# Scheduling of the PSUM partial-sum copies on the Scalar engine in the first feed-forward's early phase

A Trainium2 kernel in raw Bass, reviewed for correctness before it was run.

## The reference

~~~python
import math
import jax, jax.numpy as jnp
from jax import lax
import numpy as np
D_MODEL = 2048
BATCH = 1
SEQ = 256
DEPTH = 1
CHUNK = 64
EPS = 1e-6
N_MOD = 9
D_FF = 5632
SSD_D_INNER = 2048
SSD_HEAD_DIM = 64
SSD_HEADS = SSD_D_INNER // SSD_HEAD_DIM
SSD_GROUPS = 8
SSD_STATE = 128
SSD_CONV = 4
SSD_XBC = SSD_D_INNER + 2 * SSD_GROUPS * SSD_STATE
ATT_HEADS = 16
ATT_KV_HEADS = 4
ATT_HEAD_DIM = 128
ATT_WIDTH = ATT_HEADS * ATT_HEAD_DIM
ATT_KV_WIDTH = ATT_KV_HEADS * ATT_HEAD_DIM
IDX_HEADS = 16
IDX_HEAD_DIM = 64
TOPK_MAX = 256
Q_BLOCK = 128
ALIBI_MAX_BIAS = 8.0
N_BRANCH = 2
IN_SPLITS = (SSD_D_INNER, SSD_XBC, SSD_HEADS, ATT_WIDTH, ATT_KV_WIDTH, ATT_KV_WIDTH,
             IDX_HEADS * IDX_HEAD_DIM, IDX_HEAD_DIM, IDX_HEADS, N_BRANCH * D_MODEL)
D_IN_PROJ = sum(IN_SPLITS)
kernel_name = 'hybrid_ssd_dsa_macaron_block'
def _rms(x, w):
    xf = x.astype(jnp.float32)
    y = xf * lax.rsqrt(jnp.mean(xf * xf, axis=-1, keepdims=True) + EPS)
    return (y * w.astype(jnp.float32)).astype(x.dtype)
def _modulate(x, shift, scale):
    return x * (1 + scale[:, None, :]) + shift[:, None, :]
def _swiglu(x, w1, w3, w2):
    return (jax.nn.silu(x @ w1) * (x @ w3)) @ w2
def _split_cols(u):
    outs, off = [], 0
    for n in IN_SPLITS:
        outs.append(u[..., off:off + n])
        off += n
    return outs
def _causal_dwconv(x, w, b):
    k, ch = w.shape
    y = lax.conv_general_dilated(x, w[:, None, :].astype(x.dtype), window_strides=(1,),
                                 padding=[(k - 1, 0)], dimension_numbers=('NWC', 'WIO', 'NWC'),
                                 feature_group_count=ch)
    return y + b
def _ssd_scan(xdt, dta, bm, cm):
    b, L, G, R, P = xdt.shape
    N = bm.shape[-1]
    nc = L // CHUNK
    def to_chunks(a):
        return jnp.moveaxis(a.reshape(b, nc, CHUNK, *a.shape[2:]), 1, 0)
    causal = jnp.tril(jnp.ones((CHUNK, CHUNK), bool))[None, :, :, None, None]
    def step(state, inp):
        xc, ac, bc, cc = inp
        acum = jnp.cumsum(ac, axis=1)
        seg = acum[:, :, None] - acum[:, None, :]
        decay = jnp.exp(jnp.where(causal, seg, -jnp.inf))
        cb = jnp.einsum('btgn,bsgn->btsg', cc, bc)
        y_diag = jnp.einsum('btsg,btsgr,bsgrp->btgrp', cb, decay, xc)
        y_off = jnp.einsum('btgn,bgrpn,btgr->btgrp', cc, state, jnp.exp(acum))
        a_last = acum[:, -1]
        w_s = jnp.exp(a_last[:, None] - acum)
        new_state = state * jnp.exp(a_last)[..., None, None] + jnp.einsum(
            'bsgn,bsgr,bsgrp->bgrpn', bc, w_s, xc)
        return new_state.astype(jnp.float32), (y_diag + y_off).astype(jnp.float32)
    state0 = jnp.zeros((b, G, R, P, N), jnp.float32)
    xs = (to_chunks(xdt), to_chunks(dta), to_chunks(bm), to_chunks(cm))
    _, ys = lax.scan(step, state0, xs)
    return jnp.moveaxis(ys, 0, 1).reshape(b, L, G, R, P).astype(xdt.dtype)
def _ssd_branch(z, xbc, dt_raw, conv_w, conv_b, dt_bias, a_log, d_skip, norm_w):
    b, L, _ = z.shape
    R = SSD_HEADS // SSD_GROUPS
    xbc = jax.nn.silu(_causal_dwconv(xbc, conv_w, conv_b))
    xs = xbc[..., :SSD_D_INNER].reshape(b, L, SSD_GROUPS, R, SSD_HEAD_DIM)
    bm = xbc[..., SSD_D_INNER:SSD_D_INNER + SSD_GROUPS * SSD_STATE].reshape(b, L, SSD_GROUPS, SSD_STATE)
    cm = xbc[..., SSD_D_INNER + SSD_GROUPS * SSD_STATE:].reshape(b, L, SSD_GROUPS, SSD_STATE)
    dt = jax.nn.softplus((dt_raw + dt_bias).astype(jnp.float32)).reshape(b, L, SSD_GROUPS, R)
    a = -jnp.exp(a_log.astype(jnp.float32)).reshape(SSD_GROUPS, R)
    y = _ssd_scan(xs * dt[..., None].astype(xs.dtype), dt * a, bm, cm)
    y = y + d_skip.reshape(SSD_GROUPS, R)[:, :, None] * xs
    y = y.reshape(b, L, SSD_D_INNER) * jax.nn.silu(z)
    y = _rms(y.reshape(b, L, SSD_GROUPS, SSD_D_INNER // SSD_GROUPS),
             norm_w.reshape(SSD_GROUPS, SSD_D_INNER // SSD_GROUPS))
    return y.reshape(b, L, SSD_D_INNER)
def _alibi_slopes():
    h = jnp.arange(1, ATT_HEADS + 1, dtype=jnp.float32)
    return jnp.exp2(-ALIBI_MAX_BIAS * h / ATT_HEADS)
def _dsa_branch(q, k, v, q_idx, k_idx, w_idx, positions, q_norm_w, k_norm_w):
    b, L, _ = q.shape
    rq = ATT_HEADS // ATT_KV_HEADS
    top_k = min(TOPK_MAX, L // 4)
    q = _rms(q.reshape(b, L, ATT_HEADS, ATT_HEAD_DIM), q_norm_w).reshape(b, L, ATT_KV_HEADS, rq, ATT_HEAD_DIM)
    k = _rms(k.reshape(b, L, ATT_KV_HEADS, ATT_HEAD_DIM), k_norm_w)
    v = v.reshape(b, L, ATT_KV_HEADS, ATT_HEAD_DIM)
    q_idx = q_idx.reshape(b, L, IDX_HEADS, IDX_HEAD_DIM)
    key_chunk = positions // CHUNK
    slopes = _alibi_slopes().reshape(ATT_KV_HEADS, rq)
    idx_scale = (IDX_HEAD_DIM * IDX_HEADS) ** -0.5
    att_scale = ATT_HEAD_DIM ** -0.5
    nblk = L // Q_BLOCK
    gather = jax.vmap(lambda arr, ix: arr[ix])
    def blocks(a):
        return jnp.moveaxis(a.reshape(b, nblk, Q_BLOCK, *a.shape[2:]), 1, 0)
    def one_block(inp):
        qb, qib, wb, pb = inp
        qchunk = pb // CHUNK
        rel = jax.nn.relu(jnp.einsum('bthd,bsd->bths', qib, k_idx))
        score = jnp.einsum('bths,bth->bts', rel, wb).astype(jnp.float32) * idx_scale
        admissible = key_chunk[:, None, :] <= qchunk[:, :, None]
        score = jnp.where(admissible, score, -jnp.inf)
        _, sel = lax.top_k(score, top_k)
        k_sel = gather(k, sel)
        v_sel = gather(v, sel)
        p_sel = gather(positions, sel)
        valid = (p_sel // CHUNK) <= qchunk[..., None]
        dist = jnp.abs(pb[..., None] - p_sel).astype(jnp.float32)
        logits = jnp.einsum('btgrd,btkgd->btgrk', qb, k_sel).astype(jnp.float32) * att_scale
        logits = logits - slopes[None, None, :, :, None] * dist[:, :, None, None, :]
        logits = jnp.where(valid[:, :, None, None, :], logits, -jnp.inf)
        probs = jax.nn.softmax(logits, axis=-1).astype(v.dtype)
        return jnp.einsum('btgrk,btkgd->btgrd', probs, v_sel)
    out = lax.map(one_block, (blocks(q), blocks(q_idx), blocks(w_idx), blocks(positions)))
    return jnp.moveaxis(out, 0, 1).reshape(b, L, ATT_WIDTH)
def _mixer(hn, positions, w_in, conv_w, conv_b, dt_bias, a_log, d_skip, ssd_norm,
           q_norm_w, k_norm_w, w_br_ssd, w_br_att, w_out):
    b, L, _ = hn.shape
    u = hn @ w_in
    z, xbc, dt_raw, q, k, v, q_idx, k_idx, w_idx, gate_logits = _split_cols(u)
    y_ssd = _ssd_branch(z, xbc, dt_raw, conv_w, conv_b, dt_bias, a_log, d_skip, ssd_norm)
    y_att = _dsa_branch(q, k, v, q_idx, k_idx, w_idx, positions, q_norm_w, k_norm_w)
    g = jax.nn.sigmoid(gate_logits).reshape(b, L, N_BRANCH, D_MODEL)
    merged = g[:, :, 0] * (y_ssd @ w_br_ssd) + g[:, :, 1] * (y_att @ w_br_att)
    return merged @ w_out
def setup_inputs(seed: int = 0) -> dict:
    key = jax.random.key(seed)
    ks = jax.random.split(key, 32)
    f32 = jnp.float32
    def nrm(k, shape, fan_in, gain=1.0):
        return jax.random.normal(k, shape, f32) * (gain * fan_in ** -0.5)
    def gain(k, shape):
        return 1.0 + 0.02 * jax.random.normal(k, shape, f32)
    x = jax.random.normal(ks[0], (BATCH, SEQ, D_MODEL), f32)
    c = jax.random.normal(ks[1], (BATCH, D_MODEL), f32)
    start = jax.random.randint(ks[2], (BATCH, 1), 0, 8, jnp.int32) * CHUNK
    positions = (start + jnp.arange(SEQ, dtype=jnp.int32)[None, :]).astype(jnp.int32)
    dt0 = jnp.exp(jax.random.uniform(ks[3], (DEPTH, SSD_HEADS), f32, math.log(1e-3), math.log(1e-1)))
    return {
        'x': x,
        'c': c,
        'positions': positions,
        'w_ada': nrm(ks[4], (DEPTH, D_MODEL, N_MOD * D_MODEL), D_MODEL, 0.5),
        'b_ada': 0.01 * jax.random.normal(ks[5], (DEPTH, N_MOD * D_MODEL), f32),
        'norm_ffn1': gain(ks[6], (DEPTH, D_MODEL)),
        'ffn1_w1': nrm(ks[7], (DEPTH, D_MODEL, D_FF), D_MODEL),
        'ffn1_w3': nrm(ks[8], (DEPTH, D_MODEL, D_FF), D_MODEL),
        'ffn1_w2': nrm(ks[9], (DEPTH, D_FF, D_MODEL), D_FF),
        'norm_mix': gain(ks[10], (DEPTH, D_MODEL)),
        'w_in': nrm(ks[11], (DEPTH, D_MODEL, D_IN_PROJ), D_MODEL),
        'ssd_conv_w': nrm(ks[12], (DEPTH, SSD_CONV, SSD_XBC), SSD_CONV),
        'ssd_conv_b': 0.01 * jax.random.normal(ks[13], (DEPTH, SSD_XBC), f32),
        'ssd_dt_bias': dt0 + jnp.log(-jnp.expm1(-dt0)),
        'ssd_a_log': jnp.log(jax.random.uniform(ks[14], (DEPTH, SSD_HEADS), f32, 1.0, 16.0)),
        'ssd_d': gain(ks[15], (DEPTH, SSD_HEADS)),
        'ssd_norm': gain(ks[16], (DEPTH, SSD_D_INNER)),
        'q_norm': gain(ks[17], (DEPTH, ATT_HEAD_DIM)),
        'k_norm': gain(ks[18], (DEPTH, ATT_HEAD_DIM)),
        'w_br_ssd': nrm(ks[19], (DEPTH, SSD_D_INNER, D_MODEL), SSD_D_INNER),
        'w_br_att': nrm(ks[20], (DEPTH, ATT_WIDTH, D_MODEL), ATT_WIDTH),
        'w_out': nrm(ks[21], (DEPTH, D_MODEL, D_MODEL), D_MODEL),
        'norm_ffn2': gain(ks[22], (DEPTH, D_MODEL)),
        'ffn2_w1': nrm(ks[23], (DEPTH, D_MODEL, D_FF), D_MODEL),
        'ffn2_w3': nrm(ks[24], (DEPTH, D_MODEL, D_FF), D_MODEL),
        'ffn2_w2': nrm(ks[25], (DEPTH, D_FF, D_MODEL), D_FF),
    }
def reference(x, c, positions, w_ada, b_ada, norm_ffn1, ffn1_w1, ffn1_w3, ffn1_w2, norm_mix, w_in,
              ssd_conv_w, ssd_conv_b, ssd_dt_bias, ssd_a_log, ssd_d, ssd_norm, q_norm, k_norm,
              w_br_ssd, w_br_att, w_out, norm_ffn2, ffn2_w1, ffn2_w3, ffn2_w2):
    h = x
    c_act = jax.nn.silu(c)
    for l in range(DEPTH):
        mod = c_act @ w_ada[l] + b_ada[l]
        sh1, sc1, g1, sh2, sc2, g2, sh3, sc3, g3 = jnp.split(mod, N_MOD, axis=-1)
        hn = _modulate(_rms(h, norm_ffn1[l]), sh1, sc1)
        h = h + 0.5 * g1[:, None, :] * _swiglu(hn, ffn1_w1[l], ffn1_w3[l], ffn1_w2[l])
        hn = _modulate(_rms(h, norm_mix[l]), sh2, sc2)
        h = h + g2[:, None, :] * _mixer(hn, positions, w_in[l], ssd_conv_w[l], ssd_conv_b[l],
                                        ssd_dt_bias[l], ssd_a_log[l], ssd_d[l], ssd_norm[l],
                                        q_norm[l], k_norm[l], w_br_ssd[l], w_br_att[l], w_out[l])
        hn = _modulate(_rms(h, norm_ffn2[l]), sh3, sc3)
        h = h + 0.5 * g3[:, None, :] * _swiglu(hn, ffn2_w1[l], ffn2_w3[l], ffn2_w2[l])
    return h
_drawn_inputs = setup_inputs
def setup_inputs(seed=0):
    import zlib
    import numpy as np
    out = dict(_drawn_inputs(seed))
    spreads = {}
    factors = {'b_ada': 4.66,
     'norm_ffn1': 8.0,
     'norm_mix': 4.638,
     'ssd_conv_b': 64.0,
     'ssd_d': 64.0,
     'ssd_norm': 64.0,
     'q_norm': 23.807,
     'k_norm': 24.474,
     'norm_ffn2': 22.068}
    for name, (base, spread) in spreads.items():
        noise = np.random.default_rng([zlib.crc32(name.encode()), seed]).standard_normal(out[name].shape)
        drawn = base * np.exp(spread * noise) if base else spread * noise
        out[name] = __import__('jax').numpy.asarray(drawn.astype(out[name].dtype))
    for name, factor in factors.items():
        out[name] = (out[name] * factor).astype(out[name].dtype)
    return out
~~~

## The kernel before

This version passed the check below.

Parts that the change does not touch are left out, as marked.

~~~python
from contextlib import ExitStack
import numpy as np
import concourse.bass as bass
from concourse import mybir
F32 = mybir.dt.float32
F32R = mybir.dt.float32r
I32 = mybir.dt.int32
ALU = mybir.AluOpType
ACT = mybir.ActivationFunctionType
AX = mybir.AxisListType
P = 128
T = 256
HALF = T // P
D = 2048
KT = D // P
FF = 5632
NB = 512
FBLK = FF // NB
QB = D // NB
UNIT = 2 * NB
UPB = KT // 2
RAW = 4
SPLIT = 4
LAG = 3
WIDE = T + 32
SHIFT = slice(T, T + 2)
EPS = 1e-6
CHUNK = 64
N_MOD = 9
ADA_COLS = 1024
ADA_RING = 4
ADA_DEEP = 8
ADA_AHEAD = 6
FEWER_FROM = 18
N_ADA = N_MOD * D // ADA_COLS
ADA_FIRST = 4
ADA_SHARE = (1, 4, 7)
N_SHARE = len(ADA_SHARE)
ADA_PEELED = (2, 2)
ADA_TRIP = 2
FOLD = 32
FOLD_COLS = 256
LOOP_FROM = (4, 2)
BLOCKED_FROM = (4, 1)
BLOCKED = tuple(FBLK - 1 - o for o in BLOCKED_FROM)
BANDS = P // 32
TRIPS = tuple((FBLK - 1 - o) // 2 - 1 for o in LOOP_FROM)
ADA_MIX = ADA_FIRST + ADA_PEELED[0] + ADA_TRIP * (TRIPS[0] + 1)
ADA_MIXED = 1
ADA_MERGE = ADA_MIX + ADA_MIXED
ADA_FFN2 = ADA_MERGE + QB - 1
SSD_H = 32
GROUPS = 8
# ... lines 54 to 65 left out
HEADS = 16
KVH = 4
HD = 128
IDX_H = 16
TOPK = min(256, T // 4)
NEG = -1.0e30
TAKEN = -3.0e38
MASKED = 1.0e30
# ... lines 74 to 87 left out
def build(nc, x, c, positions, w_ada, b_ada, norm_ffn1, ffn1_w1, ffn1_w3, ffn1_w2, norm_mix, w_in,
# ... lines 89 to 99 left out
    KB = 1024
    raw = place("raw", region(RAW * UNIT * 4), [RAW, UNIT])
    w_hi = place("w_hi", region(SPLIT * UNIT * 4), [SPLIT, UNIT], F32R)
    w_lo = place("w_lo", region(SPLIT * UNIT * 4), [SPLIT, UNIT], F32R)
    xT = place("xT", region(2 * KT * T * 4), [2, KT, T], F32R)
    xT_hi, xT_lo = xT[:, 0], xT[:, 1]
# ... lines 106 to 190 left out
    PADW = T + 4
# ... lines 192 to 234 left out
    gate_dram = nc.dram_tensor("gate_rows", (3, KT, P), F32).ap()
    act_dram = nc.dram_tensor("act_bands", (P, BANDS, UNIT // BANDS), F32).ap()
    xs_dram = nc.dram_tensor("xs_bands", (P, BANDS, UNIT // BANDS), F32).ap()
    y_dram = nc.dram_tensor("y_bands", (P, BANDS, P), F32).ap()
    cum_dram = nc.dram_tensor("cum_rows", (SSD_H, T), F32).ap()
    h_dram = nc.dram_tensor("h_spill", (P, HALF, D), F32).ap()
    psum = ctx.enter_context(nc.psum_tensor("psum", [P, 8, NB], F32))
    def sem(name):
        return ctx.enter_context(nc.semaphore(name))
# ... lines 244 to 382 left out
    FFN_UNITS = FBLK * 3 * UPB
    WBLOCKS = ([("b", i, B0 + i * NB) for i in range(2)] + [("c", i, C0 + i * NB) for i in range(2)]
# ... lines 385 to 387 left out
    NW = len(WBLOCKS)
    MIX = FFN_UNITS
    FRONT = MIX + 2 * UPB
    FRONT_COLS = SSD_H + G0 - KI0
    FRONT_KT = KT // 2
    FRONT_UNITS = range(FRONT, FRONT + 2)
    FRONT_END = FRONT + 2
    start = [MIX, MIX + UPB] + [FRONT_END + UPB * b for b in range(NW - 2)]
    PLAIN_BANKS = (0, 1, 6, 7)
    WIDE_BANKS = ((0, 6), (4, 2))
# ... lines 398 to 400 left out
    MBODY = 5 * UPB
    M2 = M1 + (QB - 2) * MBODY
    MEND = M1 + (QB - 1) * MBODY
    kind = [w[0] for w in WBLOCKS]
    at_block = {k: kind.index(k) for k in ("b", "c", "xs", "z", "qi", "k", "v", "q")}
    ssd_start = [start[at_block["z"] + 1 + g] for g in range(GROUPS)]
    index_slot = [start[at_block["k"]] + 1 + 2 * j for j in range(8)]
    ROUNDS_AT = (3, 4, 6, 7, 9, 10, 12, 13)
    assert len(ROUNDS_AT) == TOPK // 8
    CUM_AT = FRONT_END + 2 * UPB
# ... lines 411 to 413 left out
    Y_ADDS = [0, (FBLK - 1 + QB - 1) * QB]
    Y_MIX = (FBLK - 1) * QB
    ffn_w = [(ffn1_w1[0], ffn1_w3[0], ffn1_w2[0]), (ffn2_w1[0], ffn2_w3[0], ffn2_w2[0])]
    ffn_norm_col = [16, 48]
    FIRST = 3 * UPB
    FIRST_BANK = (0, 2, 6)
    SET_TILES = ((0, 4), (4, 4), (8, 4), (12, 4))
    SET_START = (0, 16, 32, 48, 64)
    SETS = len(SET_TILES)
    PIECES = SET_START[-1]
    LATE = (43, 16)
    def some(w, block, units):
        return [(w, block, u) for u in units]
    EARLY = (some("w3", 1, (0, 1)) + some("w1", 0, (0,)) + some("w1", 2, (0, 1)) + some("w1", 0, (1,))
# ... lines 428 to 440 left out
    RESIDENT = {("w1", 0): 0, ("w3", 0): 2, ("w1", 1): 6}
    KEPT = [("w3", 1), ("w1", 2), ("w3", 2), ("w1", 3), ("w3", 3), ("w1", 4)]
    KEPT_TO = [at_unit["w3", 1, 1], at_unit["w1", 2, 1], at_unit["w3", 2, 1], at_unit["w1", 3, 1],
               at_unit["w3", 3, 3], at_unit["w1", 4, 3]]
    ADDED = [(0, at_unit["w3", 1, 5], 4), (1, at_unit["w1", 2, 5], 4), (0, at_unit["w3", 1, 7], 4),
             (1, at_unit["w1", 2, 7], 0), (2, at_unit["w3", 2, 7], 2), (3, at_unit["w1", 3, 7], 0),
             (4, at_unit["w3", 3, 7], 2), (5, at_unit["w1", 4, 7], 0)]
    SUM_AT = {at_unit["w1", 1, 0]: 1, at_unit["w1", 1, 2]: 2, at_unit["w1", 1, 4]: 3}
    SUM_LAST = at_unit["w1", 1, 4]
    TURN_AT = [at_unit["w3", 1, 6], at_unit["w1", 2, 6], at_unit["w1", 3, 5], at_unit["w1", 4, 6]]
    TURN_BANK = [0, 6, 4, 4]
    SPLIT_AFTER = (15, 16, 17, 18, 20, 21, 22, 23, 25, 26, 27, 28, 31, 32, 33, 34, 35, 36, 37, 38, 39, 41, 42, 43, 44,
                   46, 47, 48, 49, 50, 51, 52, 53, 54, 55, 57, 58, 59, 60, 62, 63)
    SCALE_AFTER = (15, 32, 48)
    ROWS_AFTER = (16, 17, 33, 34, 49, 50)
    FIRST_UNITS_AFTER = (10, 12, 14, 15)
    FOLD_AT = {20: (0, 0), 24: (0, 1), 28: (0, 2), 32: (0, 3), 39: (1, 0), 41: (1, 1), 43: (1, 2), 45: (1, 3)}
    FOLD_LAST = {39: range(4)}
    GATE_BANK = (2, 2, 2)
# ... lines 460 to 487 left out
    MOVED_AT = 8
    MERGED_AT = 12
    BLOCK = 3 * UPB
    SECOND = 2 * UPB
    PEELED = (len(EARLY), FIRST + SECOND + BLOCK)
    BODY = 2 * BLOCK
    CLOSING = [(9, 0), (9, 1), (10, 0), (10, 1), (9, 2), (10, 2), (9, 3), (10, 3)]
    CLOSING_BANK = (6, 4, 6, 4)
    PIECES_OUT = ((0, 0, NB, 4), (1, 0, NB // 2, 5), (1, NB // 2, NB // 2, 0))
    MIX_CLOSING = [(o - FBLK + QB, q) for o, q in CLOSING]
# ... lines 498 to 573 left out
    def ada_unit_after(where, w):
# ... lines 575 to 580 left out
        else:
            at = [1 + i * 7 // 4 for i in range(KT)]
        return at.index(w) if w in at else None
    def light(w):
        return w % UPB not in ((3, 4, 5) if w <= 5 * UPB else (0, 6, 7)) if w < 9 * UPB else w == 9 * UPB + 1 or w % UPB in (0, 3, 5, 6)
    MIXED_STEPS = [(ADA_MIX + i, k, None) if k < KT else (ADA_MIX + i, None, k - KT)
                   for i in range(ADA_MIXED) for k in range(KT + ADA_COLS // FOLD_COLS)]
    MIXED_AT = dict(zip([w for w in range(UPB + 6, 16 * UPB) if light(w)][::2], MIXED_STEPS))
# ... lines 589 to 593 left out
    BATCHES = ((ADA_FIRST, ADA_MIX), (ADA_MIX, ADA_FFN2), (ADA_FFN2, N_ADA))
# ... lines 595 to 600 left out
    SECOND_BANKS = (2, 0, 2, 4)
# ... lines 602 to 757 left out
                if near in ADA_SHARE:
                    pool.wait_ge(ada_taken, ada_shared(near + 1))
                else:
                    pool.wait_ge(ada_used, ada_own(near + 1))
            sources = first_sources_of(m)
            for r, source in enumerate(sources):
                size = ADA_COLS // len(sources)
                dst = ada_row(slot)[:, r * size:(r + 1) * size].rearrange("p (c n) -> p c n", c=2)
                pool.dma_start(dst, source).then_inc(first_in[slot], 16)
        def move_merged(b):
            pool.wait_ge(merged_blocked, b + 1)
            pool.dma_start(act_dram, mrg_blk[:]).then_inc(merged_stored, 16)
            pool.wait_ge(merged_stored, 16 * (b + 1))
            for to in range(BANDS):
                pool.dma_start(mT_raw[32 * to:32 * (to + 1)],
                               act_dram[:, to, :].rearrange("(b c) n -> c b n", b=BANDS)).then_inc(merged_moved, 16)
        def bands_to(dst, src, moved):
            for to in range(BANDS):
                pool.dma_start(dst[32 * to:32 * (to + 1)], src[:, to, :].rearrange("(b c) n -> c b n", b=BANDS)).then_inc(moved, 16)
        def move_act(o):
            i = moves_before(o)
            pool.wait_ge(act_blocked, i + 1)
            pool.dma_start(act_dram, act_blk[:]).then_inc(act_stored, 16)
            pool.wait_ge(act_stored, 16 * (i + 1))
            for to in range(BANDS):
                pool.dma_start(aT_raw[32 * to:32 * (to + 1)],
                               act_dram[:, to, :].rearrange("(b c) n -> c b n", b=BANDS)).then_inc(act_moved, 16)
        for m in range(ADA_DEEP + 2):
            load_first(m)
        pool.wait_ge(sums_ready, 1)
        inverse_root(rstd[:], rbase[:], row_sums[:], D, rstd_ready)
        for m in range(ADA_DEEP + 2, PIECES):
            load_first(m)
        pool.wait_ge(xn_turned, UPB)
        nc.gpsimd.memset(y[:], 0.0).then_inc(y_zero, 1)
        for o in range(BLOCKED_FROM[0], FBLK - 1):
            move_act(o)
        gate(0)
        norm(1)
        pool.wait_ge(squares, 2 * QB)
        nc.gpsimd.memset(padded[:, :, :, 0:3], 0.0).then_inc(pads, 1)
        for n in range(MIX, M1):
            for b in range(NW):
                if kind[b] == "xs" and n == end[b] + 10:
                    i = WBLOCKS[b][1]
                    pool.wait_ge(xs_blocked, i + 1)
                    pool.dma_start(xs_dram, xs_blk[:]).then_inc(xs_stored, 16)
                    pool.wait_ge(xs_stored, 16 * (i + 1))
                    bands_to(xs_raw, xs_dram, xs_moved)
            for g in range(GROUPS):
                if n == ssd_start[g] + 9:
                    pool.wait_ge(y_squares, g + 1)
                    inverse_root(y_rstd[:], y_base[:], y_sum[:], T, y_rstd_ready)
                if n == ssd_start[g] + 10:
                    pool.wait_ge(y_blocked, g + 1)
                    pool.dma_start(y_dram, y_blk).then_inc(y_stored, 16)
                if n == ssd_start[g] + 12:
                    pool.wait_ge(y_stored, 16 * (g + 1))
                    bands_to(y_raw_t, y_dram, y_moved)
            for i, b in enumerate([at_block["k"]] + [at_block["q"] + j for j in range(4)]):
                if n == end[b] + 3:
                    pool.wait_ge(head_sums, i + 1)
                    inverse_root(h_rstd[:], h_base[:], h_sum[:], HD, head_rstd)
        for b in range(QB - 1):
            move_merged(b)
        gate(1)
        norm(2)
        pool.wait_ge(squares, 3 * QB)
        nc.gpsimd.memset(y[:], 0.0).then_inc(y_zero, 1)
        for o in range(FBLK + BLOCKED_FROM[1], 2 * FBLK - 1):
            move_act(o)
        gate(2)
    @block.scalar
    def _(act):
        done = [0]
        def rows(dst, src):
            act.dma_start(dst, src).then_inc(rows_in, 16)
        act.dma_start(c_row[0:KT, :], c[0].rearrange("(r n) -> r n", n=P)).then_inc(c_in, 16)
        act.wait_ge(cols_ready, 1)
        nc.scalar.activation(cact[:], vecT[:, 0:KT], ACT.Silu).then_inc(cact_ready, 1)
        row = 0
        for v, count in ((c, 16), (norm_ffn1, 16), (norm_mix, 16), (norm_ffn2, 16), (ssd_norm, 16),
                         (ssd_conv_b, 32), (q_norm, 1), (k_norm, 1)):
            rows(vecs[row:row + count, :], v[0].rearrange("(r n) -> r n", n=P))
            row += count
        rows(convs[:], ssd_conv_w[0].rearrange("j (r n) -> (j r) n", n=P))
        rows(badas[:, 0, :], b_ada[0][0:P * P].rearrange("(r n) -> r n", n=P))
        rows(badas[0:16, 1, :], b_ada[0][P * P:].rearrange("(r n) -> r n", n=P))
        def cast_units(upto):
            while done[0] < upto:
                cast(At(done[0]))
                done[0] += 1
        def cast(n):
            act.wait_ge(raw_in[n.slot(RAW)], n.count(each=RAW, plus=1) * 16)
            if n.n0 >= SPLIT:
                act.wait_ge(unit_done, n.count(plus=1 - SPLIT))
            size = UNIT
            if n.per == 0 and n.n0 in FRONT_UNITS:
                act.wait_ge(front_in[n.n0 - FRONT], 16)
                size = FRONT_KT * FRONT_COLS
            nc.scalar.activation(w_hi[:, n.slot(SPLIT), 0:size], raw[:, n.slot(RAW), 0:size], ACT.Copy).then_inc(hi_ready, 1)
        def small_loads():
            def spread(dst, src):
                act.dma_start(dst, src.rearrange("(o n) -> o n", o=1).broadcast_to((P, src.shape[0]))).then_inc(pos_in, 16)
            spread(dt_bias[:], ssd_dt_bias[0])
            spread(a_exp[:], ssd_a_log[0])
            spread(skip[:], ssd_d[0])
            spread(pos_row[:], positions[0])
            act.dma_start(pos_col[:], positions[0].rearrange("(s p) -> p s", p=P),
                          allow_slow_non_contiguous=True).then_inc(pos_in, 16)
        def a_exp_out():
            act.wait_ge(pos_in, 16 * 5)
            nc.scalar.activation(a_exp[:], a_exp[:], ACT.Exp).then_inc(a_exp_ready, 1)
        def square(f, q):
            cols = slice(q * NB, (q + 1) * NB)
            for half in range(HALF):
                if f and q == QB - 1:
                    act.wait_ge(half_ready, f) if half == 0 else act.wait_ge(h_ready, f * QB)
                ins = nc.scalar.activation(y[:, half, cols], h[:, half, cols], ACT.Square,
                                           accum_out=ssum[:, half, q:q + 1])
            ins.then_inc(squares, 1)
        def stage(f, j):
            act.wait_ge(xn_turned, UPB * f + j + 1)
            bank = turn_bank(j)
            if f == 0:
                ins = nc.scalar.activation(xT_raw[:, 2 * j:2 * j + 2, :], psum[:, bank, :].rearrange("p (k t) -> p k t", k=2), ACT.Copy)
            else:
                for k in range(2):
                    ins = nc.scalar.activation(xT_raw[:, 2 * j + k, :], psum[:, bank, k * T:(k + 1) * T], ACT.Copy,
                                               scale=scale_col[:, 2 * j + k:2 * j + k + 1])
            ins.then_inc(staged, 1)
        def plain_hi(f, j):
            act.wait_ge(staged, UPB * f + j + 1)
            nc.scalar.activation(xu_hi[:, 2 * j:2 * j + 2, 0:T], xT_raw[:, 2 * j:2 * j + 2, :], ACT.Copy).then_inc(uhi_ready, 1)
        def norm_first():
            act.wait_ge(x_in, 16)
            for q in range(QB):
                square(0, q)
            act.wait_ge(rstd_ready, 1)
            for half in range(HALF):
                nc.scalar.activation(y[:, half, :], h[:, half, :], ACT.Copy, scale=rstd[:, half:half + 1]).then_inc(xn_ready, 1)
            for j in range(UPB):
                stage(0, j)
            cast_units(2)
            rows_of_set(0)
            cast_units(SPLIT)
        def gate_copy(k):
            act.wait_ge(gate_turned, k + 1)
            nc.scalar.activation(gate_rows[0:KT, :], psum[0:KT, GATE_BANK[k], 0:P], ACT.Copy).then_inc(gate_copied, 1)
        def norm(f):
            cast_units(norm_base(f) + 7)
            for j in range(UPB):
                act.wait_ge(xm_ready, UPB * f + j + 1)
                for k in range(2):
                    col = mod_cols((0, 3, 6)[f]).start + 2 * j + k
                    ins = nc.scalar.activation(xT_hi[:, 2 * j + k, :], norm_tmp[:, j % 2, k, :], ACT.Identity,
                                               bias=modT[:, col:col + 1])
                ins.then_inc(xhi_ready, 1)
                cast_units(norm_base(f) + j + 7)
        def rows_of_set(e):
            act.wait_ge(scale_ready, e + 1)
            for j in (2 * e, 2 * e + 1):
                if j >= 2:
                    act.wait_ge(xlo_ready, j - 1)
                for k in range(2):
                    col = 2 * j + k
                    ins = nc.scalar.activation(norm_tmp[:, j % 2, k, :], xT_raw[:, col, :], ACT.Identity,
                                               scale=scale_col[:, col:col + 1], bias=modT[:, col:col + 1])
                ins.then_inc(xm_ready, 1)
                act.wait_ge(xm_ready, j + 1)
                nc.scalar.activation(xT_hi[:, 2 * j:2 * j + 2, :], norm_tmp[:, j % 2], ACT.Copy).then_inc(xhi_ready, 1)
        def keep(i):
            act.wait_ge(unit_done, KEPT_TO[i] + 1)
            nc.scalar.activation(kept(i), psum[:, 4:4 + HALF, :], ACT.Copy).then_inc(part_kept, 1)
        def silu_kept(o, i):
            act.wait_ge(part_added, [a[0] for a in ADDED[2:]].index(i) + 3)
            act.wait_ge(prod_ready, o)
            nc.scalar.activation(silu_a[:], kept(i), ACT.Silu).then_inc(silu_ready, 1)
        def silu(o, bank=0):
            act.wait_ge(prod_ready, o.count()) if o.n0 else None
            nc.scalar.activation(silu_a[:], psum[:, bank:bank + HALF, :], ACT.Silu).then_inc(silu_ready, 1)
        def silu_plain(o):
            act.wait_ge(prod_ready, o)
            act.wait_ge(xlo_ready, UPB * 3)
            act.wait_ge(plain_scaled, 2)
            for k in range(4):
                ins = nc.scalar.activation(silu_fm[:, k, :], act_fm[:, k, :], ACT.Silu, bias=shift_sum[:, k:k + 1])
            ins.then_inc(silu_ready, 1)
        def moved_hi(o, n):
            act.wait_ge(act_moved, moves(o).count(plus=1) * 16 * BANDS)
            act.wait_ge(unit_done, n.count())
            for half in range(HALF):
                ins = nc.scalar.activation(by_tokens(aT_hi, half), by_bands(half), ACT.Copy)
            ins.then_inc(ahi_ready, 1)
        def act_hi(o, bank=4, dst=aT_hi):
            act.wait_ge(act_turned, turns(o).count(plus=1))
            nc.scalar.activation(dst[:], psum[:, bank:bank + 2, :].rearrange("p b (k t) -> p (b k) t", k=2),
                                 ACT.Copy).then_inc(ahi_ready, 1)
        def early():
            for n in range(SPLIT, len(EARLY)):
                cast_units(n + 1)
                if n - 3 in KEPT_TO:
                    keep(KEPT_TO.index(n - 3))
                if n - 2 in SUM_AT:
                    rows_of_set(SUM_AT[n - 2])
                if n == at_unit["w2", 0, 0]:
                    small_loads()
                if n == at_unit["w2", 3, 0]:
                    a_exp_out()
                if n - 3 == at_unit["w1", 0, 7]:
                    act.wait_ge(unit_done, n - 2)
                    silu(At(0), RESIDENT["w1", 0])
                if n - 2 in TURN_AT:
                    o = TURN_AT.index(n - 2)
                    act_hi(At(o), TURN_BANK[o])
                if n - 3 == at_unit["w1", 1, 7]:
                    act.wait_ge(unit_done, n - 2)
                    silu(At(1), RESIDENT["w1", 1])
                for o, i in ((2, 1), (3, 3), (4, 5)):
                    if n - 4 == at_unit["w1", o, 7]:
                        silu_kept(o, i)
        def ffn(f):
            n0 = ffn_base[f]
            o0 = f * FBLK
            if f == 0:
                early()
            else:
                cast_units(n0 + 2 * UPB + 2)
                silu_plain(o0)
                cast_units(n0 + 2 * UPB + 4)
                act.wait_ge(prod_ready, o0 + 1)
                nc.scalar.activation(aT_hi[:], act_fm, ACT.Copy).then_inc(ahi_ready, 1)
            def second(n, o):
                for u in range(SECOND):
                    cast_units(n.n0 + u + 1)
                    if u == 4:
                        act.wait_ge(unit_done, n.n0)
                        silu(o + 1, FIRST_BANK[2])
            def hidden(n, o):
                for u in range(BLOCK):
                    if n.per:
                        cast(n + u)
                    else:
                        cast_units(n.n0 + u + 1)
                    if u == MOVED_AT and blocked(o):
                        moved_hi(o, n)
                    if u == 7 and not blocked(o):
                        act_hi(o)
                    if u == UPB - 1 + LAG:
                        act.wait_ge(unit_done, (n + UPB).count())
                        silu(o + 1)
            if f:
                second(At(n0 + FIRST), At(o0))
                hidden(At(n0 + FIRST + SECOND), At(o0 + 1))
            with act.Fori(0, TRIPS[f]) as trip:
                for e in range(2):
                    hidden(At(n0 + PEELED[f] + e * BLOCK, BODY, trip), At(o0 + LOOP_FROM[f] + e, 2, trip))
            done[0] = n0 + PEELED[f] + TRIPS[f] * BODY
            hidden(At(done[0]), At(o0 + FBLK - 3))
            n, o = done[0], o0 + FBLK - 2
            for u in range(2 * UPB):
                cast_units(n + u + 1)
                if u == MOVED_AT and blocked(At(o)):
                    moved_hi(At(o), At(n))
                if u == 7 and not blocked(At(o)):
                    act_hi(At(o))
                if u == UPB - 1 + LAG:
                    act.wait_ge(unit_done, n + UPB)
                    silu(At(o + 1))
            n += 2 * UPB
            cast_units(n + 5)
            act_hi(At(o + 1), 0, aT2_hi)
            cast_units(n + 6)
            gate_copy(2 * f)
            if f == 1:
                cast_units(n + 2 * UPB)
                return
            close_tail(1, n)
        def close_tail(f, n):
            cast_units(n + 12)
            for q in range(QB):
                if q < QB - 1:
                    act.wait_ge(h_ready, (f - 1) * QB + q + 1)
                square(f, q)
                if f == 1 and q == QB - 1:
                    act.dma_start(h_dram, h[:]).then_inc(h_spilled, 16)
                if q == QB - 1:
                    cast_units(n + 2 * UPB + SPLIT + 2)
                if q == 0:
                    act.wait_ge(scale_ready, SETS + f)
                if q == 0:
                    nc.scalar.activation(xu_hi[:, :, SHIFT], twice(modT[:, mod_cols(3 * f)]), ACT.Copy).then_inc(shift_hi, 1)
                for j in (2 * q, 2 * q + 1):
                    cast_units(n + min((15 if j >= 4 else 13) + j, 2 * UPB + SPLIT))
                    stage(f, j)
                    plain_hi(f, j)
            cast_units(n + 2 * UPB + SPLIT)
        def pair(b):
            return 2 * (b % 2)
        def conv_in(b):
            act.wait_ge(unit_done, end[b])
            act.wait_ge(pads, 1)
            if b >= 2:
                act.wait_ge(taps, 12 * (b - 1))
            if b >= 1:
                act.wait_ge(conv_out, b)
            if b > at_block["xs"]:
                act.wait_ge(xs_blocked, b - at_block["xs"])
            if b == 0:
                act.wait_ge(plain_scaled, 1)
                for k in range(4):
                    ins = nc.scalar.activation(padded[:, 0, k, 3:3 + T], conv[:, k, :], ACT.Identity, bias=shift_sum[:, k:k + 1])
                ins.then_inc(plain_shifted, 1)
                act.wait_ge(plain_shifted, 1)
                for k in range(4):
                    ins = nc.scalar.activation(conv[:, k, :], padded[:, 0, k, 3:3 + T], ACT.Identity,
                                               scale=convT[:, 112 + k:113 + k], bias=vecT[:, 96 + k:97 + k])
                ins.then_inc(pair_read[0], 1)
                return
            for j in range(2):
                src = psum[:, pair(b) + j, :].rearrange("p (k t) -> p k t", k=2)
                nc.scalar.activation(padded[:, b % 2, 2 * j:2 * j + 2, 3:3 + T], src, ACT.Copy)
            channel = {"xs": 0, "b": 16, "c": 24}[kind[b]] + 4 * WBLOCKS[b][1]
            for k in range(4):
                ins = nc.scalar.activation(conv[:, k, :], psum[:, pair(b) + k // 2, (k % 2) * T:(k % 2 + 1) * T],
                                           ACT.Identity, scale=convT[:, 96 + channel + k:97 + channel + k],
                                           bias=vecT[:, 80 + channel + k:81 + channel + k])
            ins.then_inc(pair_read[b % 2], 1)
        def wide_copy(b):
            act.wait_ge(unit_done, end[b])
            act.wait_ge(pads, 1)
            act.wait_ge(taps, 12 * (b - 1))
            for i, bank in enumerate(WIDE_BANKS[b % 2]):
                ins = nc.scalar.activation(padded[:, b % 2, 2 * i:2 * i + 2, 3:3 + T], psum[:, bank:bank + 2, 0:T], ACT.Copy)
            ins.then_inc(wide_copied, 1)
        def conv_first(b):
            act.wait_ge(pair_read[b % 2], b // 2 + 1)
            act.wait_ge(conv_out, b)
            if b > at_block["xs"]:
                act.wait_ge(xs_blocked, b - at_block["xs"])
            channel = 4 * WBLOCKS[b][1]
            for k in range(4):
                ins = nc.scalar.activation(conv[:, k, :], padded[:, b % 2, k, 3:3 + T], ACT.Identity,
                                           scale=convT[:, 96 + channel + k:97 + channel + k],
                                           bias=vecT[:, 80 + channel + k:81 + channel + k])
            ins.then_inc(first_tap_ready, 1)
        def conv_silu(b):
            act.wait_ge(taps, 12 * (b + 1))
            i = WBLOCKS[b][1]
            dst = {"xs": conv, "b": bT, "c": cT}[kind[b]]
            first = 0 if kind[b] == "xs" else 4 * i
            nc.scalar.activation(dst[:, first:first + 4, :], conv[:], ACT.Silu).then_inc(conv_out, 1)
        def by_group(bank):
            return psum[:, bank, :].rearrange("p (g n) -> p g n", g=2)
        def xs_out(b):
            i = WBLOCKS[b][1]
            act.wait_ge(xs_moved, 16 * BANDS * (i + 1))
            act.wait_ge(cum_stored, 16)
            for g in range(2):
                for half in range(HALF):
                    src = xs_raw[:].rearrange("p b (g k s c) -> p g s k b c", g=2, s=HALF, c=32)[:, g, half]
                    dst = xs[:, 2 * i + g, half, :].rearrange("p (k b c) -> p k b c", b=BANDS, c=32)
                    ins = nc.scalar.activation(dst, src, ACT.Copy)
            ins.then_inc(xs_ready, 1)
        def z_out(b):
            i = WBLOCKS[b][1]
            act.wait_ge(unit_done, end[b])
            for half in range(HALF):
                ins = nc.scalar.activation(zs[:, 2 * i:2 * i + 2, half, :], by_group(pair(b) + half), ACT.Silu)
            ins.then_inc(pair_read[b % 2], 1)
        def front_copy():
            act.wait_ge(unit_done, FRONT_END)
            nc.scalar.activation(front_fm[0:FRONT_COLS, :], psum[0:FRONT_COLS, 5, 0:T], ACT.Copy).then_inc(front_copied, 1)
        def front_out():
            act.wait_ge(front_turned, 1)
            act.wait_ge(dt_step, 2)
            key_weight = psum[:, 4, 0:2 * FRONT_COLS].rearrange("p (s n) -> p s n", s=2)[:, :, SSD_H:]
            nc.scalar.activation(wi[:], key_weight[:, :, 64:80], ACT.Copy, scale=float((64 * IDX_H) ** -0.5))
            for e in range(2):
                ins = nc.scalar.activation(ki_tok[:, :, e, :], key_weight[:, :, 0:64], ACT.Copy)
            ins.then_inc(front_read, 1)
            nc.scalar.activation(sp_e[:], sp_e[:], ACT.Exp, scale=-1.0).then_inc(dt_exp, 1)
        def kiT_out():
            act.wait_ge(ki_turned, 1)
            nc.scalar.activation(kiT[:], psum[:, 5, 0:T], ACT.Copy).then_inc(kiT_ready, 1)
        def qi_out(b):
            i = WBLOCKS[b][1]
            act.wait_ge(unit_done, end[b])
            for j in range(2):
                ins = nc.scalar.activation(qiT[:, 4 * i + 2 * j:4 * i + 2 * j + 2, :],
                                           psum[:, pair(b) + j, :].rearrange("p (k t) -> p k t", k=2), ACT.Copy)
            ins.then_inc(pair_read[b % 2], 1)
        def v_out(b):
            act.wait_ge(unit_done, end[b])
            act.wait_ge(h_spilled, 16)
            for half in range(HALF):
                ins = nc.scalar.activation(vt_hi[:, half, :], psum[:, pair(b) + half, :], ACT.Copy)
            ins.then_inc(head_ready, 1)
        def head_squares(i, b):
            act.wait_ge(unit_done, end[b])
            if i:
                act.wait_ge(head_sums, i)
# ... lines 1160 to 1348 left out
    def _(dve):
        done = [0]
        def sub(n):
            dve.wait_ge(hi_ready, n.count(plus=1))
            size = FRONT_KT * FRONT_COLS if n.per == 0 and n.n0 in FRONT_UNITS else UNIT
            nc.vector.tensor_tensor(w_lo[:, n.slot(SPLIT), 0:size], raw[:, n.slot(RAW), 0:size],
                                    w_hi[:, n.slot(SPLIT), 0:size], ALU.subtract).then_inc(split_ready, 1)
        def sub_units(upto):
            while done[0] < upto:
# ... lines 1358 to 1489 left out
        def norm_first():
            for m in range(PIECES):
# ... lines 1492 to 1499 left out
                if m in SCALE_AFTER:
                    mod_first(SCALE_AFTER.index(m))
                if m in ROWS_AFTER:
                    lo(0, ROWS_AFTER.index(m))
                if m in SPLIT_AFTER[1:]:
                    early_step(SPLIT_AFTER.index(m))
            for n in range(done[0], SUM_LAST + 2):
                early_step(n)
# ... lines 1508 to 1608 left out
        def early_step(n):
# ... lines 1610 to 1621 left out
            if n - 2 in TURN_AT:
                o = TURN_AT.index(n - 2)
                act_lo(At(o), TURN_BANK[o])
            if n == len(EARLY) - UPB:
# ... lines 1626 to 2175 left out
    def _(pe):
        def turn(dst, src, rows_=P):
            return nc.tensor.transpose(dst, src, ident[0:rows_, 0:rows_])
        def unit(n, hi, lo, kt, bank, first, last):
            pe.wait_ge(split_ready, n.count(plus=1))
            s = n.slot(SPLIT)
            for half in range(HALF):
                toks = slice(half * P, (half + 1) * P)
# ... lines 2184 to 2191 left out
        def last_quarter_unit(n, hi, lo, kt, first, last):
            pe.wait_ge(split_ready, n + 1)
            s = n % SPLIT
            for half, at, size, bank in PIECES_OUT:
                toks = slice(half * P, (half + 1) * P)
# ... lines 2197 to 2295 left out
        def early():
            pe.wait_ge(staged, UPB)
            for n, (w, block, u) in enumerate(EARLY):
# ... lines 2299 to 2305 left out
                if n in TURN_AT:
                    o = TURN_AT.index(n)
                    if TURN_BANK[o] == 4:
                        pe.wait_ge(y_added, o * QB)
# ... lines 2310 to 2326 left out
                if first and (w, block) in KEPT:
                    i = KEPT.index((w, block))
                    if n < KEPT_TO[3] and i:
                        pe.wait_ge(part_kept, i)
                    if n == at_unit["w3", 3, 0]:
# ... lines 2332 to 2451 left out
        def fm_unit(n, kt, bank, first, last):
            pe.wait_ge(split_ready, n + 1)
            s = n % SPLIT
            for j in range(4):
                o = psum[:, bank + j // 2, (j % 2) * T:(j % 2 + 1) * T]
# ... lines 2457 to 2463 left out
        def fm_wide(n, kt, banks, first, last):
            pe.wait_ge(split_ready, n + 1)
            s = n % SPLIT
            for j in range(4):
                bank = banks[j // 2] + j % 2
# ... lines 2469 to 2490 left out
        def plain_unit(f, n, kt, first, last):
            pe.wait_ge(split_ready, n + 1)
            s = n % SPLIT
            wide = slice(0, T + 2)
            for j in range(4):
# ... lines 2496 to 2503 left out
        def front_unit(n):
            pe.wait_ge(split_ready, n + 1)
            s = n % SPLIT
            o = psum[0:FRONT_COLS, 5, 0:T]
            for kk in range(FRONT_KT):
# ... lines 2509 to 2536 left out
        def ssd_y(g):
# ... lines 2538 to 2543 left out
            plain(psum[:, 4, 0:T], cb[:, 1, :], x_far[:].rearrange("p k d -> p (k d)")).then_inc(y_raw, 1)
        def index(j):
            if j == 0:
                qb = at_block["qi"] + 1
# ... lines 2548 to 2721 left out
        def side(n):
# ... lines 2723 to 2728 left out
            for j in range(8):
                if n == index_slot[j]:
                    index(j)
            for a in range(HEADS):
                if n == att_slot[a]:
# ... lines 2734 to 2742 left out
_INS = ['x', 'c', 'positions', 'w_ada', 'b_ada', 'norm_ffn1', 'ffn1_w1', 'ffn1_w3', 'ffn1_w2', 'norm_mix', 'w_in',
        'ssd_conv_w', 'ssd_conv_b', 'ssd_dt_bias', 'ssd_a_log', 'ssd_d', 'ssd_norm', 'q_norm', 'k_norm',
        'w_br_ssd', 'w_br_att', 'w_out', 'norm_ffn2', 'ffn2_w1', 'ffn2_w3', 'ffn2_w2']
def kernel(**inputs):
# ... lines 2747 to 2750 left out
    for name in _INS:
        a = np.ascontiguousarray(inputs[name])
        arrays[f"in_{name}"] = a
        args.append(nc.dram_tensor(f"in_{name}", a.shape, mybir.dt.from_np(a.dtype), kind="ExternalInput").ap())
    out = nc.dram_tensor("out", (1, T, D), F32, kind="ExternalOutput").ap()
# ... lines 2756 to 2759 left out
~~~

## The change

During the early units of the first FFN, PE accumulates short partial sums in PSUM banks 4 and 5, and the Scalar engine copies each into `kept(i)` so that the banks can be used for the next block. The change issues the first four copies one step sooner relative to the weight casts: the first one ahead of the cast of unit 4, and the next three two units after the unit they follow instead of three. PE then waits less on `part_kept` before it starts the next kept block. The last two copies stay where they were.

~~~diff
--- before.py
+++ after.py
@@ -954,10 +954,14 @@
             nc.scalar.activation(dst[:], psum[:, bank:bank + 2, :].rearrange("p b (k t) -> p (b k) t", k=2),
                                  ACT.Copy).then_inc(ahi_ready, 1)
         def early():
             for n in range(SPLIT, len(EARLY)):
+                if n == SPLIT:
+                    keep(0)
                 cast_units(n + 1)
-                if n - 3 in KEPT_TO:
+                if n - 2 in KEPT_TO[1:4]:
+                    keep(KEPT_TO.index(n - 2))
+                if n - 3 in KEPT_TO[4:]:
                     keep(KEPT_TO.index(n - 3))
                 if n - 2 in SUM_AT:
                     rows_of_set(SUM_AT[n - 2])
                 if n == at_unit["w2", 0, 0]:
~~~

## The check

The check is the build for the chip, then a run in the instruction-level simulator with its race detector on. The run must end, and the outputs must be finite and agree with the reference within bounds. The ways it can end:

A. it passes
B. a data race: two accesses to the same memory (SBUF, PSUM or DRAM) that nothing orders, a PSUM bank conflict among them
C. a semaphore race: a wait that different increments can meet, or an increment or clear that is not ordered with a wait and can change what the wait sees
D. deadlock or hang: instructions wait on each other for ever, whether the build finds the cycle, the simulator stops, or the run times out
E. NaN or inf turns up in an output or on the way
F. wrong values: finite, but they differ from the reference by more than the check allows
G. a read of memory that was never written or still holds another tile's data, or an access out of bounds
H. the build refuses the kernel: no space, an operand or instruction that the hardware rules do not allow, or a check of the builder such as low-precision accumulation
I. the chip stops the program with an error

## The review, before the run

The edit only moves instructions within the Scalar engine's `early()` stream. No wait value, operand or increment changes. The risks are a new cycle between ACT, DVE and PE, a lost ordering on `kept(i)` or banks 4 and 5, and a copy emitted twice or never.

**Emission count.** The visible start of `EARLY` gives w3/1 units at 0 and 1, w1/0/0 at 2, w1/2 at 3 and 4, and w1/0/1 at 5. So `KEPT_TO[0]` is 1 and `KEPT_TO[1]` is 4.
- `keep(0)` is issued once at `n == SPLIT`; the old test `n - 3 in KEPT_TO` also gave n = 4, but after the cast.
- `KEPT_TO[1:4]` fires at `KEPT_TO[i] + 2`, which is n = 6 for i = 1. `KEPT_TO[4:]` fires at +3 as before.
- The slices are disjoint and order is kept if `KEPT_TO` ascends, so `part_kept` still counts 1 to 6, all from ACT.

**Deadlock at `keep(0)` (tightest place).** ACT now waits for `unit_done` ≥ 2 before casting unit 4, where that cast alone needed only 1.
- `norm_first` on ACT has already run `cast_units(SPLIT)`, so `hi_ready` reaches 4 and DVE can split units 0 to 3.
- Units 0 and 1 read tiles 0 to 3, which `rows_of_set(0)` has written.
- On DVE, `ROWS_AFTER` puts `lo(0, 0)` and `lo(0, 1)` after pieces 16 and 17. `SPLIT_AFTER` puts `early_step(1)` to `early_step(3)` at pieces 16 to 18.
- DVE first needs cast 4 in `early_step(4)`, at piece 20, behind everything unit 1 needs. PE can finish unit 1 and release ACT.

**Deadlock at `keep(1)` to `keep(3)`.** At step n, units 0 to n are cast, and ACT waits for unit n−2. That unit needs `split_ready` ≥ n−1, hence `hi_ready` ≥ n−1, already given. Two units of slack remain. PE's `pe.wait_ge(part_kept, i)` before the first unit of kept block i asks for copies of earlier blocks only. `rows_of_set(1)` belongs two steps after w1/1/0; its set feeds tiles 4 to 7, which a kept block ending at unit index 1 does not read.

**PSUM banks 4 and 5.** PE writes, ACT reads in `keep`. `act.wait_ge(unit_done, KEPT_TO[i] + 1)` is unchanged and covers the last matmul of the block. The unit that follows an early kept block goes to a resident bank pair (0, 2 or 6). The next writer of bank 4 waits on `part_kept`. With these waits in place, the earlier read here conflicts with nothing that the later read did not.

**Ordering on `kept(i)`.** Its placement is not shown, so it could overlay a region with earlier users. What the move removes in front of the copy is one cast's waits: `raw_in` for unit n and `unit_done` ≥ n−3. The copy's own `unit_done` wait is stronger than the latter. A finished unit also implies that its DVE split and everything before it on DVE is done. Only ordering through the raw load's issue could be lost, and nothing visible hangs on that. The DVE additions in `ADDED` come later and get the copy no later than before.

**Cast rings.** `w_hi` slot reuse still waits for `unit_done` of n−SPLIT. The raw ring's waits are untouched. Delaying a cast behind a copy can make DVE wait and, through its split, the loader and PE.

**Numerics and operands.** The same data is copied with the same `ACT.Copy` in the same arithmetic order, so values do not move. Shapes and dtypes are unchanged, and the last read of each partial sum still precedes its overwrite.

The place that deserves the least trust is `keep(0)` ahead of `cast_units(5)`. It is the one copy that holds back a cast without a newer unit already in hand, and PE's lines between units 0 and 1 are partly hidden. Units 2 and 3 are still queued there, and no visible dependency of unit 1 lies past cast 3.

Chances: A 0.89, B 0.04, C 0.01, D 0.04, E 0.005, F 0.01, G 0.003, H 0.001, I 0.001.

Forecast: A

## The result

The version passed the check.

## An earlier try

An earlier version of this change deadlocked:

~~~text
DeadlockException: Deadlock detected!
simulate(): machine quiescent with 7 timeline(s) still parked — deadlock:
  core 0 I-11492: parked on SemWait { wait: SyncWait { sync_type: semaphore, id: 121, ant_name: Some("part_kept"), wait_mode: sem_ge_imm, wait_value: Some(1), wait_reg: None }, receive_overhead_ns: 12 }
  core 0 I-204: parked on SemWait { wait: SyncWait { sync_type: semaphore, id: 105, ant_name: Some("split_ready"), wait_mode: sem_ge_imm, wait_value: Some(8), wait_reg: None }, receive_overhead_ns: 0 }
  core 0 I-2996: parked on SemWait { wait: SyncWait { sync_type: semaphore, id: 119, ant_name: Some("ada_used"), wait_mode: sem_ge_imm, wait_value: Some(22), wait_reg: None }, receive_overhead_ns: 8 }
  core 0 I-3451: parked on SemWait { wait: SyncWait { sync_type: semaphore, id: 106, ant_name: Some("unit_done"), wait_mode: sem_ge_imm, wait_value: Some(5), wait_reg: None }, receive_overhead_ns: 8 }
  core 0 I-3453: parked on DeviceAcquire { device: Engine { engine: Activation, component: WAIT_STAGE }, role: OTHER, parts: DeviceParts { mask: 65535, mode: 0 } }
[cut]
~~~

From that version to this one:

~~~diff
--- before.py
+++ after.py
@@ -949,20 +949,22 @@
             for half in range(HALF):
                 ins = nc.scalar.activation(by_tokens(aT_hi, half), by_bands(half), ACT.Copy)
             ins.then_inc(ahi_ready, 1)
         def act_hi(o, bank=4, dst=aT_hi):
             act.wait_ge(act_turned, turns(o).count(plus=1))
             nc.scalar.activation(dst[:], psum[:, bank:bank + 2, :].rearrange("p b (k t) -> p (b k) t", k=2),
                                  ACT.Copy).then_inc(ahi_ready, 1)
         def early():
             for n in range(SPLIT, len(EARLY)):
+                if n == SPLIT:
+                    keep(0)
                 cast_units(n + 1)
-                if n - 2 in KEPT_TO[0:4]:
+                if n - 2 in KEPT_TO[1:4]:
                     keep(KEPT_TO.index(n - 2))
                 if n - 3 in KEPT_TO[4:]:
                     keep(KEPT_TO.index(n - 3))
                 if n - 2 in SUM_AT:
                     rows_of_set(SUM_AT[n - 2])
                 if n == at_unit["w2", 0, 0]:
                     small_loads()
                 if n == at_unit["w2", 3, 0]:
                     a_exp_out()
~~~

## Why

The edit moves instructions inside the Scalar engine's `early()` stream only. The risk lies in where each `keep(i)` lands against the casts, and the earlier try shows what a small slip there does.

**The first copy must exist.** `EARLY` opens with `some("w3", 1, (0, 1)) + some("w1", 0, (0,)) + some("w1", 2, (0, 1))`. So `KEPT_TO[0]` is 1 and `KEPT_TO[1]` is 4. The passing version before gave `n - 3 = 1` at n = 4, the first value of `range(SPLIT, len(EARLY))`. The earlier try tested `n - 2 in KEPT_TO[0:4]`, which hits 1 only at n = 3, outside the loop. `keep(0)` was never emitted, and the build accepted that.

**How that hung.**
- On PE, the first unit of the second kept block is unit 3, `("w1", 2, 0)`. Before it stands `pe.wait_ge(part_kept, i)` with i = 1. Units 3 and 4 come after that wait, so `unit_done` can reach only 3.
- On ACT, with `keep(0)` missing, the first copy in code order is `keep(1)`, at n = 6 and after `cast_units(7)`. It begins with `act.wait_ge(unit_done, KEPT_TO[i] + 1)`, which is 5. Its `part_kept` increment comes after that wait.
- PE therefore waits for an increment that sits behind ACT's wait, and ACT waits for units that sit behind PE's wait.

The tool text agrees: `part_kept` with `wait_value: Some(1)`, and `unit_done` with `wait_value: Some(5)`. The parked waits on `split_ready` ≥ 8 and `ada_used` ≥ 22 fit a downstream stall: seven units were cast by then, and the Pool stream waits on `ada_used`. The printed text does not name the engine of each wait; that part is read from the code.

**Why the final placement holds.** `if n == SPLIT: keep(0)` emits the copy once. It stands before `cast_units(5)`, which is the point the earlier rule wanted: after cast 3 and before cast 4. It waits for `unit_done` ≥ 2. `norm_first` has already run `rows_of_set(0)` and `cast_units(SPLIT)`, so units 0 to 3 are cast and the tiles of set 0 are written. PE needs no later cast for units 0 and 1. Had `keep(0)` stood before `rows_of_set(0)`, unit 0 would lack its x tiles, and a similar cycle would be expected (not run).

**The moved copies 1 to 3.** At step n, `cast_units(n + 1)` comes first and the copy waits for unit n − 2, so the cast that unit needs is always in the past. The last two copies keep the old offset of three. The slices `KEPT_TO[1:4]` and `KEPT_TO[4:]` are disjoint and leave out index 0, so no copy is doubled. A doubled `keep` would raise `part_kept` early and let PE overwrite banks 4 and 5 before the right copy (not run).

**PSUM banks 4 and 5.** PE writes them and `keep` reads `psum[:, 4:4 + HALF, :]`. The read waits on `unit_done` as before. The next PE write waits on `part_kept` for the early blocks. Neither wait changed, and the race detector reported nothing.

**Not settled.** The places of `KEPT_TO[2]` and `KEPT_TO[3]` in `EARLY`, the region behind `kept(i)` and PE's wait for the later kept blocks are in lines left out. The passing run covers them only as a whole. No time for either version is shown, so the speed gain is open.

## On a chip

The simulator pass leaves open whether PE's write and ACT's read of banks 4 and 5 stay apart under the chip's own timing. The Trainium skill's page "PSUM — Partial Sum Buffer" says that two engines on one bank and quadrant at once raise a collision error instead of waiting; here the visible `unit_done` and `part_kept` waits order the two for the early blocks, and PE's wait for the later kept blocks is not shown.

## The review in hindsight

The forecast was right. The step that decided it was the emission count: "`keep(0)` is issued once at `n == SPLIT`; the old test `n - 3 in KEPT_TO` also gave n = 4, but after the cast." Together with the named risk of a copy emitted "twice or never", it tests exactly what the earlier try failed.

One flaw is real. The review calls `keep(0)` "the one copy that holds back a cast without a newer unit already in hand", yet the next sentence says that units 2 and 3 are still queued. `keep(0)` waits for unit 1 with cast 3 already issued. `keep(1)` waits for unit 4 with cast 6 already issued. The slack is two casts in both cases, so by that count `keep(0)` was no tighter than the other moved copies.

## What to carry to other kernels

When an offset such as `n - 3` becomes `n - 2` in a loop that emits instructions, compute the loop index of every hit and compare it with the loop's bounds. A hit below the first index drops the instruction and its semaphore increment, here without the build refusing the kernel, and the next waiter can then close a cycle with a later copy. After such a shift, count the increments again from the first one, and check, through every engine involved, that what each moved wait needs does not depend on anything its own engine issues after that wait.
